# A change to a kernel

A Trainium2 kernel in raw Bass. Each change is traced through the code before it is run; then its result is given, and at the end why.

## The inputs

From the reference program:

~~~python
D_MODEL = 1024
BATCH = 1
SEQ = 256
DEPTH = 2
MIX_WIDTH = D_MODEL
M_HEADS = 4
M_HEAD_DIM = (MIX_WIDTH // 2) // M_HEADS
M_WIDTH = M_HEADS * M_HEAD_DIM
A_HEADS = 8
A_HEAD_DIM = (MIX_WIDTH - M_WIDTH) // A_HEADS
A_WIDTH = A_HEADS * A_HEAD_DIM
D_FF = 4 * D_MODEL
CONV_WIDTH = 5
M_CHUNK = 64
DILATED_PATTERNS = ((128, 1), (512, 4), (2048, 16))
BAND_BLOCK = 64
ROPE_THETA = 10000.0
NORM_EPS = 1e-6
NEG_INF = -1e30
IN_SPLITS = (M_WIDTH, M_WIDTH, M_WIDTH, M_WIDTH, 2 * M_HEADS, 2 * M_HEADS, A_WIDTH, A_WIDTH, A_WIDTH)
IN_WIDTH = 4 * M_WIDTH + 4 * M_HEADS + 3 * A_WIDTH
N_MIXERS = 2
POOL_WINDOWS = (2, 4, 8, 16)
POOL_GROUPS = len(POOL_WINDOWS)
POOL_GROUP_DIM = D_MODEL // POOL_GROUPS
N_HEADS = 16
N_KV_GROUPS = 4
HEADS_PER_GROUP = N_HEADS // N_KV_GROUPS
HEAD_DIM = D_MODEL // N_HEADS
Q_DIM = N_HEADS * HEAD_DIM
KV_DIM = N_KV_GROUPS * HEAD_DIM
N_BRANCHES = 3
IN_PROJ_DIM = Q_DIM + 2 * N_BRANCHES * KV_DIM + N_BRANCHES * N_HEADS
CMP_STRIDE = 16
def setup_inputs(seed=0):
    out = dict(first_inputs(seed))
    for name, value in second_inputs(seed + 1).items():
        if name != "x":
            out[name + "_2"] = value
    return out
def setup_inputs(seed=0):
    import zlib
    import numpy as np
    out = dict(_drawn_inputs(seed))
    spreads = {}
    factors = {'gate_i_b': 8.0,
     'head_norm_g': 3.848,
     'nsa_pe_k_2': 8.0,
     'nsa_w1_k_2': 3.085,
     'nsa_w2_k_2': 3.171,
     'nsa_pe_v_2': 3.909}
    for name, (base, spread) in spreads.items():
        noise = np.random.default_rng([zlib.crc32(name.encode()), seed]).standard_normal(out[name].shape)
        drawn = base * np.exp(spread * noise) if base else spread * noise
        out[name] = __import__('jax').numpy.asarray(drawn.astype(out[name].dtype))
    for name, factor in factors.items():
        out[name] = (out[name] * factor).astype(out[name].dtype)
    return out
~~~

## The kernel

This version passes the check below. Parts that the changes do not touch are left out, as marked.

~~~python
import math
from contextlib import ExitStack
import numpy as np
import concourse.bass as bass
from concourse import mybir
F32 = mybir.dt.float32
F32R = mybir.dt.float32r
I32 = mybir.dt.int32
ALU = mybir.AluOpType
ACT = mybir.ActivationFunctionType
AX = mybir.AxisListType
P = 128
S = 256
D = 1024
KB = D // P
# ... lines 16 to 19 left out
ALPHA = (2 * 2) ** 0.25
N_EXP = 8
FE = 3584
FF2 = 2816
def constants():
    parts, at = [], {}
    n = 0
    def add(name, a):
# ... lines 28 to 30 left out
        parts.append(a)
# ... lines 32 to 59 left out
    for g, w in enumerate((2, 4, 8, 16)):
# ... lines 61 to 66 left out
    return at, np.concatenate(parts, axis=1), pool.reshape(P, -1)
class Op:
    def __init__(self, eng, fn, waits, part):
        self.eng, self.fn, self.waits, self.part = eng, fn, waits, part
        self.used = self.own = False
        self.extra = 0
        self.unit = None
        self.sem = self.value = None
class Mark:
    def __init__(self, sem, value):
        self.sem, self.value = sem, value
class End:
# ... lines 79 to 84 stand in the diff
        self.parts = ["first"]
        self.part = "first"
        self.q = {}
        self.last = {}
        self.dcount = {}
        self.ends = []
    def enter(self, part):
        self.part = part
        self.parts.append(part)
        self.last = {}
    def end(self, name, eng):
        m = End(name, eng)
        self.ends.append(m)
        return m
# ... lines 99 to 105 stand in the diff
            ws.append(prev)
        for w in ws:
            if isinstance(w, Op):
                w.used = True
        op = Op(eng, fn, ws, self.part)
        if own is not None:
            op.sem, op.value, op.own = own[0], own[1], True
        self.q.setdefault((self.part, eng), []).append(op)
        if chain:
            self.last[eng] = op
        return op
    def pe(self, fn, *w, own=None):
        return self.add("tensor", fn, w, False, own)
    def v(self, fn, *w):
        return self.add("vector", fn, w, True)
    def a(self, fn, *w):
        return self.add("scalar", fn, w, True)
    def dma(self, eng, sem, out, in_, *w):
        n = self.dcount[sem] = self.dcount.get(sem, 0) + 16
        self.add(eng, lambda e: e.dma_start(out, in_).then_inc(sem, 16), w, False)
        return Mark(sem, n)
    def number(self):
        count = {}
        after = {}
        for part in self.parts:
            side = part[1] if isinstance(part, tuple) else None
            if side is None or side == 0:
                base = dict(count)
            ends = {}
# ... lines 135 to 141 stand in the diff
                        n += 1
                        op.sem, op.value = self.sems[eng], n
                ends[eng] = n
                if side is not None:
                    after[(part, eng)] = (ops[-1], n)
            if side == 1:
                for eng in ends:
                    hi = max(ends[eng], first_ends[eng])
                    for p in ((part[0], 0), part):
                        op, n = after[(p, eng)]
                        op.extra = hi - n
                    ends[eng] = hi
            elif side == 0:
                first_ends = dict(ends)
            count = ends
            for m in self.ends:
                if m.part == (part[0] if side is not None else part):
                    m.sem, m.value = self.sems[m.eng], count.get(m.eng, 0)
    def emit(self, e, eng, part, seen):
        for op in self.q.get((part, eng), []):
            if op.unit is not None and op.unit >= self.n_units:
# ... lines 163 to 171 left out
            if ins is not None and (op.used or op.own):
                ins.then_inc(op.sem, 1 + op.extra)
class Banks:
    def __init__(self, psum, numbers):
        self.psum, self.numbers, self.n = psum, numbers, 0
        self.free = {}
    def take(self):
        b = self.numbers[self.n % len(self.numbers)]
        self.n += 1
        return b, self.psum[:, b, :], self.free.get(b)
    def give(self, b, *ops):
        self.free[b] = ops[-1]
def build(nc, d, out, tables):
    at, cons_cols, pool_cols = tables
    with ExitStack() as ctx:
        def sem(name):
            return ctx.enter_context(nc.semaphore(name))
        def sb(name, cols, dt=F32, rows=P):
            return ctx.enter_context(nc.sbuf_tensor(name, [rows, cols], dt))
        q = Queues(nc, {e: sem(f"s_{e}") for e in ("tensor", "vector", "scalar")})
        psum = ctx.enter_context(nc.psum_tensor("psum", [P, 8, 512], F32))
# ... lines 193 to 198 left out
        X = sb("X", 2 * D)[:].rearrange("p (t n) -> p t n", t=2)
        XTH = sb("XTH", KB * S, F32R)[:].rearrange("p (k s) -> p k s", k=KB)
        XTL = sb("XTL", KB * S, F32R)[:].rearrange("p (k s) -> p k s", k=KB)
        HTH = sb("HTH", 8 * S, F32R)[:].rearrange("p (b j s) -> p b j s", b=2, j=4)
        HTL = sb("HTL", 8 * S, F32R)[:].rearrange("p (b j s) -> p b j s", b=2, j=4)
        SML = sb("SML", 512)
        AR = sb("AR", 16416)
        flag = sb("flag", N_EXP, I32)
# ... lines 207 to 209 left out
        s_hi, s_lo, s_use = sem("s_hi"), sem("s_lo"), sem("s_use")
# ... lines 211 to 224 left out
        unit_n = [0]
        AHEAD = 2
        def split(u):
# ... lines 228 to 230 left out
            def hi(e):
# ... lines 232 to 235 left out
                return e.activation(HI[:, h:h + n], ring[:, r:r + n], ACT.Copy)
# ... lines 237 to 243 left out
            loaded = Mark(s_ring[u % NSLOT], 16 * (u // NSLOT + 1))
            used = Mark(s_use, u - NHL + 1)
            q.add("scalar", hi, (loaded, used), False, own=(s_hi, u + 1)).unit = u
            q.add("vector", lo, (Mark(s_hi, u + 1),), False, own=(s_lo, u + 1)).unit = u
        def unit(src, k, n):
            u = unit_n[0]
            unit_n[0] += 1
            if u == len(units):
                units.append((src, k, n))
# ... lines 253 to 255 left out
            split(u + AHEAD)
            h = (u % NHL) * UNIT
            view = lambda t: t[:, h:h + k * n].rearrange("p (k n) -> p k n", k=k)
            return view(HI), view(LO), Mark(s_lo, u + 1), (s_use, u + 1)
        def group3(out_ap, trios, start, stop):
            def go(e):
                n, m = 0, 3 * len(trios)
                for lh, ll, rh, rl in trios:
                    for a, b in ((lh, rh), (lh, rl), (ll, rh)):
                        ins = e.matmul(out_ap, lhsT=a, rhs=b, start=start and n == 0,
                                       stop=stop and n == m - 1)
# ... lines 267 to 273 stand in the diff
            ops = []
            for k0 in range(0, KB, kk):
                hv, lv, mk, own = unit(
                    w[k0 * P:(k0 + kk) * P, a:b].rearrange("(k p) n -> p k n", p=P), kk, n)
# ... lines 278 to 284 stand in the diff
                        ready, mk, fr if k0 == 0 else None, own=own if t == nt - 1 else None))
            return [(bk[0], bk[1][:, 0:n], o) for bk, o in zip(banks, ops)]
        def gemm_rows(w, a, kb, hb, nt, acc, start, stop, ready):
            for k0 in range(0, kb, 2):
                hv, lv, mk, own = unit(
                    w[a + k0 * P:a + (k0 + 2) * P, :].rearrange("(k p) n -> p k n", p=P), 2, D)
                for t in range(nt):
                    ts = slice(t * P, t * P + P)
                    for nh in range(2):
                        bk = acc[t * 2 + nh]
                        ns = slice(nh * 512, nh * 512 + 512)
                        first = start and k0 == 0
                        o = q.pe(group3(psum[:, bk, :], [
                            (HTH[:, hb, k0 + k, ts], HTL[:, hb, k0 + k, ts], hv[:, k, ns],
                             lv[:, k, ns]) for k in range(2)], first, stop and k0 + 2 == kb),
                            ready, mk, acc_free[bk] if first else None,
                            own=own if (t, nh) == (nt - 1, 1) else None)
# ... lines 302 to 304 left out
        def bcast(src, n):
            i = bc_n[0] % 2
            bc_n[0] += 1
            dst = bcs[:, i * D:i * D + n]
            mark = q.dma("gpsimd", s_bc[i], dst, src.partition_broadcast(P), bc_free[i])
            return i, dst, mark
        def bdone(i, op):
            bc_free[i] = op
        m_x = q.dma("sync", s_x, X, d["x"][0].rearrange("(t p) n -> p t n", p=P))
# ... lines 314 to 329 left out
        B4 = Banks(psum, [0, 1, 2, 3])
        BA = [4, 5, 6, 7]
        acc_free = [None] * 8
        def mms(b, out_ap, pairs, *waits, start=True, stop=True):
            def go(e):
                for n, (l, r) in enumerate(pairs):
                    ins = e.matmul(out_ap, lhsT=l, rhs=r, start=start and n == 0,
                                   stop=stop and n == len(pairs) - 1)
                return ins
            return q.pe(go, *waits)
        def bc3(ap, n, axis=2):
            a = ap.unsqueeze(axis)
            sh = list(a.shape)
            sh[axis] = n
            return a.to_broadcast(sh)
        def to_cols(src, dst, nblk, ready):
            op = None
            for tt in range(2):
                for k0 in range(0, nblk, 4):
                    b, bank, fr = B4.take()
                    def go(e, bank=bank, tt=tt, k0=k0):
                        for j in range(4):
                            ins = e.transpose(bank[:, j * P:(j + 1) * P], src(tt, k0 + j), ident)
                        return ins
                    t = q.pe(go, ready, fr, m_c)
                    pv = bank.rearrange("p (k s) -> p k s", k=4)
                    op = q.v(lambda e, pv=pv, k0=k0, tt=tt: e.tensor_copy(dst(k0, 4, tt), pv), t)
                    B4.give(b, op)
            return op
        def split_cols(src, ready, gain=None):
# ... lines 360 to 362 left out
            for tt in range(2):
                for k0 in range(0, KB, 4):
                    b, bank, fr = B4.take()
                    def go(e, bank=bank, tt=tt, k0=k0):
                        for j in range(4):
                            ins = e.transpose(bank[:, j * P:(j + 1) * P], src(tt, k0 + j), ident)
                        return ins
                    t = q.pe(go, ready[tt] if isinstance(ready, list) else ready, fr, m_c)
                    pv = bank.rearrange("p (k s) -> p k s", k=4)
                    xh = XTH[:, k0:k0 + 4, tt * P:(tt + 1) * P]
                    xl = XTL[:, k0:k0 + 4, tt * P:(tt + 1) * P]
                    if gain is not None:
                        tmp = AR[:, 2048 + (n % 2) * 512:2560 + (n % 2) * 512]
                        g3 = tmp.rearrange("p (k s) -> p k s", k=4)
                        t = q.v(lambda e, pv=pv, k0=k0, g3=g3: e.tensor_tensor(
                            g3, pv, bc3(gain[:, k0:k0 + 4], P), ALU.mult), t, m_p, tfree[n % 2])
                        B4.give(b, t)
                        pv = g3
                    h = q.a(lambda e, xh=xh, pv=pv: e.activation(xh, pv, ACT.Copy), t)
                    op = q.v(lambda e, xh=xh, xl=xl, pv=pv: e.tensor_tensor(
                        xl, pv, xh.bitcast(F32), ALU.subtract), h)
                    if gain is None:
# ... lines 385 to 389 left out
        def rstd_of(src, n, eps, tmp, r, *ready):
            ss = sm(1)
            o = q.a(lambda e: e.activation(tmp, src, ACT.Square, accum_out=ss), *ready)
# ... lines 393 to 396 left out
        def rms_cols(gain, ready):
            ops = []
            rows = AR[:, 0:2048].rearrange("p (t n) -> p t n", t=2)
            for tt in range(2):
                r = sm(1)
                o = rstd_of(X[:, tt, :], D, 1e-6, rows[:, tt, :], r, ready)
                ops.append(q.v(lambda e, tt=tt, r=r: e.tensor_scalar(
                    rows[:, tt, :], X[:, tt, :], r, None, ALU.mult), o))
            return split_cols(lambda tt, k: rows[:, tt, k * P:(k + 1) * P], ops, gain)
        def layer_norm(i, j, ready):
            gi, g, mg = bcast(d["ln_g_2"][i, j], D)
            bi, b, mb = bcast(d["ln_b_2"][i, j], D)
            op = ready
            for tt in range(2):
                x = X[:, tt, :]
                s1, mu, r = sm(1), sm(1), sm(1)
                q.v(lambda e, x=x, s1=s1: e.tensor_reduce(s1, x, AX.X, ALU.add), ready)
# ... lines 414 to 421 left out
        def x_cols(ready):
            return split_cols(lambda tt, k: X[:, tt, k * P:(k + 1) * P], ready)
        def rope(src, dst, nh, cos, sin, tmp, *ready):
            s1, s2 = src[:, :, 0:32], src[:, :, 32:64]
            o1, o2 = dst[:, :, 0:32], dst[:, :, 32:64]
            t = tmp[:, 0:nh * 64].rearrange("p (h c) -> p h c", h=nh)
            cb, nb = bc3(cos, nh, 1), bc3(sin, nh, 1)
            q.v(lambda e: e.tensor_tensor(o1, s1, cb, ALU.mult), *ready)
            q.v(lambda e: e.tensor_tensor(o2, s2, cb, ALU.mult))
            q.v(lambda e: e.tensor_tensor(t[:, :, 0:32], s2, nb, ALU.mult))
            last = q.v(lambda e: e.tensor_tensor(t[:, :, 32:64], s1, nb, ALU.mult))
            q.v(lambda e: e.tensor_tensor(o1, o1, t[:, :, 0:32], ALU.subtract))
            op = q.v(lambda e: e.tensor_tensor(o2, o2, t[:, :, 32:64], ALU.add))
            return last, op
        def project_out(w, yt_ready, alpha):
            op = None
            for nh in range(2):
                for tt, (k, bank, o) in enumerate(gemm_cols(w, nh * 512, nh * 512 + 512, 2, yt_ready)):
                    xs = X[:, tt, nh * 512:nh * 512 + 512]
                    op = q.v(lambda e, xs=xs, bank=bank: e.scalar_tensor_tensor(
                        xs, xs, alpha, bank, ALU.mult, ALU.add), o)
# ... lines 443 to 449 stand in the diff
            def up(c):
# ... lines 451 to 457 stand in the diff
                    B4.give(k, op)
                    parts.append(op)
                    if not second:
                        op = q.v(lambda e, g=g: e.tensor_tensor(g, g, g, ALU.mult), op)
# ... lines 462 to 468 stand in the diff
                        B4.give(k, op)
                        hh[(c, tt)] = op
            def turn(c):
                a, n = chunks[c]
                hb = c % 2
                nb = n // P
                for tt in range(nt):
                    b, bank, fr = B4.take()
                    def go(e, bank=bank, tt=tt):
                        for j in range(nb):
                            ins = e.transpose(bank[:, j * P:(j + 1) * P],
                                              GS[:, hb, tt, j * P:(j + 1) * P], ident)
                        return ins
                    t = q.pe(go, hh[(c, tt)], fr)
                    pv = bank[:, 0:n].rearrange("p (j s) -> p j s", j=nb)
                    xh = HTH[:, hb, 0:nb, tt * P:(tt + 1) * P]
                    xl = HTL[:, hb, 0:nb, tt * P:(tt + 1) * P]
                    h = q.a(lambda e, xh=xh, pv=pv: e.activation(xh, pv, ACT.Copy), t, ht_free[hb])
                    op = q.v(lambda e, xh=xh, xl=xl, pv=pv: e.tensor_tensor(
                        xl, pv, xh.bitcast(F32), ALU.subtract), h)
                    B4.give(b, op)
                hh_free[hb] = t
                ht[c] = op
            def down(c):
                a, n = chunks[c]
                o = gemm_rows(wd, a, n // P, c % 2, nt, acc, c == 0, c == nc_ - 1, ht[c])
                ht_free[c % 2] = o
# ... lines 496 to 507 stand in the diff
        def residual(alpha, last):
            op = None
            for tt in range(2):
                for nh in range(2):
                    b = BA[tt * 2 + nh]
                    xs = X[:, tt, nh * 512:nh * 512 + 512]
                    op = q.v(lambda e, xs=xs, b=b: e.scalar_tensor_tensor(
                        xs, xs, alpha, psum[:, b, :], ALU.mult, ALU.add), last)
                    acc_free[b] = op
            return op
        def softmax_block(bank, nk, nh, mask, cnt, scale, W, fr_b, o):
            pv = bank.rearrange("p (h k) -> p h k", h=nh)
            w3 = W.rearrange("p (h k) -> p h k", h=nh)
            mx, l = sm(nh), sm(nh)
            rd = q.v(lambda e: e.scalar_tensor_tensor(w3, pv, scale, bc3(mask, nh, 1),
                                                      ALU.mult, ALU.add), o, fr_b)
            q.v(lambda e: e.tensor_reduce(mx, w3, AX.X, ALU.max))
            o = q.v(lambda e: e.tensor_tensor(w3, w3, bc3(mx, nk), ALU.subtract))
            o = q.a(lambda e: e.activation(W, W, ACT.Exp), o)
            if cnt is not None:
                o = q.v(lambda e: e.tensor_tensor(w3, w3, bc3(cnt, nh, 1), ALU.mult), o)
            o = q.v(lambda e: e.tensor_reduce(l, w3, AX.X, ALU.add), o)
            return rd, o, l
        def transposed_block(blocks, PT, o, fr_pt):
            b, bank, fr = B4.take()
            nb = len(blocks)
            def go(e):
                for i, src in enumerate(blocks):
                    ins = e.transpose(bank[:, i * P:(i + 1) * P], src, ident)
                return ins
            t = q.pe(go, o, fr)
            c = q.a(lambda e: e.activation(PT[:, 0:nb * P], bank[:, 0:nb * P], ACT.Copy), t, fr_pt)
            B4.give(b, c)
            return t, c
        def attention(nblk, qT, kz, v, mask, causal, W4, PT2, obanks, ready):
            res = [[sm(2 * nblk), None] for _ in range(2)]
# ... lines 544 to 546 left out
            def weigh(n):
                qt, b = todo[n]
                nk = P if (causal and qt == 0) else S
                L = res[qt][0]
                k, bank, fr = B4.take()
                o = mms(k, bank[:, 0:2 * nk], [(qT[:, b, qt * P:(qt + 1) * P],
                                                kz(b)[:, :, 0:nk])], ready, fr)
# ... lines 554 to 560 left out
                o = q.v(lambda e: e.tensor_reduce(nm, w3, AX.X, ALU.max, negate=True))
# ... lines 562 to 572 left out
            def gather(n):
                qt, b = todo[n]
                kt = probs[n][1]
                for h in range(2):
# ... lines 577 to 580 left out
                    last = mms(ob, psum[:, ob, col:col + 64],
                               [(PT[:, (h * kt + i) * P:(h * kt + i + 1) * P], v(i, head))
                                for i in range(kt)], turned[n], acc_free[ob])
                ptfree[n % 2] = last
                res[qt][1] = last
# ... lines 586 to 593 left out
        def hybrid(l, ready):
            w_in = d["w_in"][l]
            xr = rms_cols(PR("n1g")[:, l * KB:(l + 1) * KB], ready)
# ... lines 597 to 618 left out
            def project(part):
                for tt, (k, bank, o) in enumerate(
                        gemm_cols(w_in, part * 512, part * 512 + 512, 2, xr)):
                    c = q.a(lambda e, tt=tt, bank=bank: e.activation(
                        raw[part][:, tt, :], bank, ACT.Copy), o)
                    B4.give(k, c)
                    rop[(part, tt)] = c
            def conv(part):
                for tt in range(2):
                    b, bank, fr = B4.take()
                    def go(e, tt=tt, bank=bank):
# ... lines 630 to 633 left out
                    t = q.pe(go, rop[(part, tt)], fr)
                    c = q.a(lambda e, tt=tt, bank=bank: e.activation(
                        pad[:, part * 4:part * 4 + 4, 2 + tt * P:2 + tt * P + P],
                        bank.rearrange("p (b s) -> p b s", b=4), ACT.Copy), t)
# ... lines 638 to 650 left out
            for tt, (k, bank, o) in enumerate(gemm_cols(w_in, 2048, 2064, 2, xr)):
# ... lines 652 to 657 left out
            ab, ex, ln, LF, CC, BB = (sm(16).rearrange("p (t g) -> p t g", t=2) for _ in range(6))
            o = q.v(lambda e: e.scalar_tensor_tensor(ab, f, -1.0, f, ALU.mult, ALU.max), g_op)
            o = q.a(lambda e: e.activation(ex, ab, ACT.Exp, scale=-1.0), o)
# ... lines 661 to 665 left out
            for tt, (k, bank, o) in enumerate(gemm_cols(w_in, 1024, 1536, 2, xr)):
                mv_op = q.a(lambda e, tt=tt, bank=bank: e.activation(mv[:, tt, :], bank, ACT.Copy), o)
# ... lines 668 to 672 left out
            def cums(e):
                for tt, dr, pairs in ((0, 0, [(up, 0)]), (1, 0, [(on, 0), (up, 1)]),
                                      (1, 1, [(lo, 1)]), (0, 1, [(lo, 0), (on, 1)])):
                    for n, (m, s) in enumerate(pairs):
# ... lines 677 to 685 left out
            for tt, (k, bank, o) in enumerate(gemm_cols(w_in, 1536, 2048, 2, xr)):
# ... lines 687 to 690 left out
            def tr(e, bank=bank):
# ... lines 692 to 694 left out
            o = q.pe(tr, cc_op, fr)
# ... lines 696 to 698 left out
            for qt in range(2):
                for hp in range(2):
# ... lines 701 to 709 left out
                    qs_op = q.a(lambda e, qt=qt, hp=hp, bank=bank: e.activation(
                        qks[:, qt, hp * 512:(hp + 1) * 512], bank, ACT.Copy,
# ... lines 712 to 717 left out
            def weigh(n):
                dr, qt = todo[n]
                k0, k1 = ranges[n]
                nk = k1 - k0
                cbb = BA[dr * 2:dr * 2 + 2]
                if qt == 0:
                    def cb(e):
                        for h in range(4):
                            ins = e.matmul(
                                psum[:, cbb[h // 2], (h % 2) * S:(h % 2) * S + S],
# ... lines 728 to 730 left out
                    cbo[dr] = q.pe(cb, ct_op, acc_free[cbb[0]], acc_free[cbb[1]])
# ... lines 732 to 735 left out
                for hp in range(2):
                    pv = psum[:, cbb[hp], :].rearrange("p (h k) -> p h k", h=2)
                    acc_free[cbb[hp]] = q.v(lambda e, hp=hp, pv=pv: e.tensor_tensor(
                        w3[:, hp * 2:hp * 2 + 2, :], pv[:, :, k0:k1],
                        bc3(mask[:, qt, k0:k1], 2, 1), ALU.add), cbo[dr], wf[n % 2])
                o = q.v(lambda e: e.tensor_reduce(nm, w3, AX.X, ALU.max, negate=True))
# ... lines 742 to 748 left out
            def turn(n):
                dr, qt = todo[n]
                k0, k1 = ranges[n]
                W, w3, en, o3 = logw[n]
                kt = (k1 - k0) // P
                den, ad = sm(4), sm(4)
                qv = qks[:, qt, :].rearrange("p (h k) -> p h k", h=4)
                for h in range(4):
                    w_op = q.v(lambda e, h=h: e.scalar_tensor_tensor(
                        w3[:, h, :], w3[:, h, :], 1.0, qv[:, h, k0:k1], ALU.mult, ALU.mult,
# ... lines 759 to 763 left out
                for hp in range(0, 4, 2):
# ... lines 765 to 768 left out
                    cs.append(c)
                wf[n % 2] = t
                turned[n] = cs
            def gather(n):
                dr, qt = todo[n]
                k0, k1 = ranges[n]
                kt = (k1 - k0) // P
                en = logw[n][2]
                ob, bank, fr = B4.take()
                for hp in range(0, 4, 2):
                    PT = PT2[:, hp // 2, :]
                    for h in (hp, hp + 1):
                        o = mms(ob, bank[:, h * P:(h + 1) * P],
                                [(PT[:, ((h - hp) * kt + i) * P:((h - hp) * kt + i + 1) * P],
                                  mv[:, k0 // P + i, h * P:(h + 1) * P]) for i in range(kt)],
# ... lines 784 to 803 left out
            for dst, c0 in ((aq, 2064), (ak, 2576)):
                for tt, (k, bank, o) in enumerate(gemm_cols(w_in, c0, c0 + 512, 2, xr)):
                    rd, aop = rope(bank.rearrange("p (h c) -> p h c", h=8),
                                   dst[:, tt, :].rearrange("p (h c) -> p h c", h=8), 8,
# ... lines 808 to 810 left out
            for tt, (k, bank, o) in enumerate(gemm_cols(w_in, 3088, 3600, 2, xr)):
                av_op = q.a(lambda e, tt=tt, bank=bank: e.activation(av[:, tt, :], bank, ACT.Copy), o)
                B4.give(k, av_op)
            mlstm(3)
            qt_op = to_cols(lambda tt, k: aq[:, tt, k * P:(k + 1) * P],
                            lambda k0, nb, tt: qT[:, k0:k0 + nb, tt * P:(tt + 1) * P], 4, aop)
            q.v(lambda e: e.memset(kz, 0.0), qs_op)
            for tt in range(2):
                b, bank, fr = B4.take()
                def go(e, tt=tt, bank=bank):
# ... lines 821 to 824 left out
                t = q.pe(go, aop, fr)
                pv = bank.rearrange("p (k s) -> p k s", k=4)
                q.v(lambda e, tt=tt, pv=pv: e.tensor_copy(
                    kz[0:64, :, 0, tt * P:(tt + 1) * P], pv[0:64]), t)
                kz_op = q.v(lambda e, tt=tt, pv=pv: e.tensor_copy(
                    kz[64:128, :, 1, tt * P:(tt + 1) * P], pv[64:128]))
# ... lines 831 to 833 left out
            for qt in range(2):
# ... lines 835 to 838 left out
                q.v(lambda e, tm=tm, ss=ss: e.tensor_reduce(ss, tm, AX.X, ALU.add))
# ... lines 840 to 848 left out
            res = attention(4, qT, lambda b: kz[:, b, :, :], lambda i, h: av[:, i, h * 64:h * 64 + 64],
                            C2("mask_a"), False, W4, PT2, [[BA[0]], [BA[2]]], [kz_op, av_op])
            for qt in range(2):
                L, last = res[qt]
                ob = (BA[0], BA[2])[qt]
                q.v(lambda e, L=L: e.reciprocal(L, L), last)
                y_op = q.v(lambda e, L=L, ob=ob, qt=qt: e.tensor_tensor(
                    Y[:, qt, 512:1024].rearrange("p (h c) -> p h c", h=8),
                    psum[:, ob, :].rearrange("p (h c) -> p h c", h=8), bc3(L, 64), ALU.mult), last)
                acc_free[ob] = y_op
            yt = split_cols(lambda tt, k: Y[:, tt, k * P:(k + 1) * P], y_op)
            xo = project_out(d["w_out"][l], yt, 1.0)
            xr = rms_cols(PR("n2g")[:, l * KB:(l + 1) * KB], xo)
            last = network(2, [(c * 512, 512) for c in range(8)], d["w_up"][l], 0, d["w_down"][l],
                           BA, xr)
            return residual(1.0, last)
        def final_rms(ready):
            gi, g, mg = bcast(d["final_g"], D)
            for tt in range(2):
                r = sm(1)
                rstd_of(X[:, tt, :], D, 1e-6, TMP, r, ready)
                op = q.v(lambda e, tt=tt, r=r: e.scalar_tensor_tensor(
                    X[:, tt, :], X[:, tt, :], r, g, ALU.mult, ALU.mult), mg)
            bdone(gi, op)
            return op
        def pool_layer(ready):
            si, sc, ms = bcast(d["pool_scale_2"][0], D)
            pm = AR[:, 4608:6656].rearrange("p (t g s) -> p t g s", t=2, g=4)
            mk = q.dma("gpsimd", s_p, AR[:, 4608:6656], d["poolm"], ready)
            PX = AR[:, 2048:4096].rearrange("p (k s) -> p k s", k=8)
            pw = AR[:, 6656:8704].rearrange("p (g n) -> p g n", g=8)
            mk2 = q.dma("gpsimd", s_c, pw, d["pool_w_2"][0].rearrange("g (c p) n -> p (g c) n", p=P),
                        ready)
            for kp in range(4):
                b, bank, fr = B4.take()
                def go(e, kp=kp, bank=bank):
                    for h in range(2):
                        k = kp * 2 + h
                        for jt in range(2):
                            ins = e.matmul(bank[:, h * S:(h + 1) * S],
                                           lhsT=X[:, jt, k * P:(k + 1) * P], rhs=pm[:, jt, k // 2, :],
                                           start=jt == 0, stop=jt == 1)
                    return ins
                o = q.pe(go, ready, mk, fr)
# ... lines 893 to 895 left out
            for tt in range(2):
                for nh in range(2):
                    b, bank, fr = B4.take()
                    def go(e, tt=tt, nh=nh, bank=bank):
                        for gg in range(2):
                            g = nh * 2 + gg
# ... lines 902 to 906 left out
                    o = q.pe(go, c, mk2, fr)
                    t = AR[:, 4096:4608]
                    xs = X[:, tt, nh * 512:nh * 512 + 512]
                    r = q.v(lambda e, bank=bank, t=t, nh=nh: e.tensor_tensor(
                        t, bank, sc[:, nh * 512:nh * 512 + 512], ALU.mult), o, ms)
                    B4.give(b, r)
                    op = q.v(lambda e, xs=xs, t=t: e.scalar_tensor_tensor(
                        xs, xs, ALPHA, t, ALU.mult, ALU.add))
# ... lines 915 to 917 left out
            chunks = [(c * 512, min(512, FF2 - c * 512)) for c in range(6)]
            last = network(2, chunks, d["ffn_w_gu_2"][0], FF2, d["ffn_w_down_2"][0], BA, xc)
            return layer_norm(0, 1, residual(ALPHA, last))
        def nsa(ready):
            xc = x_cols(ready)
# ... lines 923 to 946 left out
            for nh in range(2):
                for tt, (k, bank, o) in enumerate(gemm_cols(w_in, nh * 512, nh * 512 + 512, 2, xc)):
                    rd, q_op = rope(bank.rearrange("p (h c) -> p h c", h=8),
                                    Q[:, tt, nh * 512:nh * 512 + 512].rearrange("p (h c) -> p h c", h=8),
                                    8, C2("cos")[:, tt, :], C2("sin")[:, tt, :], TM[:, 0:512], o)
                    B4.give(k, rd)
            for tt, (k, bank, o) in enumerate(gemm_cols(w_in, 1024, 1536, 2, xc)):
                for kind in range(2):
                    for h in range(2):
                        c_op = q.a(lambda e, kind=kind, h=h, tt=tt, bank=bank: e.activation(
                            dup(KCD[kind][:, tt, :])[:, :, h, :],
                            bank[:, kind * 256:kind * 256 + 256].rearrange("p (g c) -> p g c", g=4),
                            ACT.Copy), o)
                B4.give(k, c_op)
            qt_op = to_cols(lambda tt, k: Q[:, tt, k * P:(k + 1) * P],
                            lambda k0, nb, tt: qT[:, k0:k0 + nb, tt * P:(tt + 1) * P], 8,
                            [q_op, c_op])
            for kind, a in enumerate((1536, 2048)):
                for tt, (k, bank, o) in enumerate(gemm_cols(w_in, a, a + 512, 2, xc)):
# ... lines 966 to 973 left out
            for tt, (k, bank, o) in enumerate(gemm_cols(w_in, 2560, 2608, 2, xc)):
# ... lines 975 to 977 left out
            for kind in range(2):
                for tt in range(2):
                    b, bank, fr = B4.take()
                    def go(e, kind=kind, tt=tt, bank=bank):
# ... lines 982 to 985 left out
                    t = q.pe(go, c_op, fr)
                    pv = bank.rearrange("p (g s) -> p g s", g=4)
                    q.v(lambda e, kind=kind, tt=tt, pv=pv: e.tensor_copy(
                        CB[kind][0:64, :, tt * P:(tt + 1) * P], pv[0:64]), t)
                    if tt == 0:
                        cb_op = q.v(lambda e, kind=kind, pv=pv: e.tensor_copy(
                            CB[kind][64:128, :, 0:P - 1], pv[64:128, :, 1:P]))
                    else:
                        cb_op = q.v(lambda e, kind=kind, pv=pv: e.tensor_copy(
                            CB[kind][64:128, :, P - 1:S - 1], pv[64:128]))
                    B4.give(b, cb_op)
            for kind in range(2):
                q.v(lambda e, kind=kind: e.memset(KZ[kind], 0.0), qt_op)
                for tt in range(2):
                    b, bank, fr = B4.take()
                    def go(e, kind=kind, tt=tt, bank=bank):
# ... lines 1002 to 1005 left out
                    t = q.pe(go, k_op, fr)
                    pv = bank.rearrange("p (k s) -> p k s", k=4)
                    q.v(lambda e, kind=kind, tt=tt, pv=pv: e.tensor_copy(
                        KZ[kind][0:64, :, 0, tt * P:(tt + 1) * P], pv[0:64]), t)
                    kz_op = q.v(lambda e, kind=kind, tt=tt, pv=pv: e.tensor_copy(
                        KZ[kind][64:128, :, 1, tt * P:(tt + 1) * P], pv[64:128]))
# ... lines 1012 to 1015 left out
            for kind, (w1n, w2n, pen) in enumerate((("nsa_w1_k_2", "nsa_w2_k_2", "pek"),
# ... lines 1017 to 1023 left out
                def go(e, kind=kind, w1=w1, bank=bank, pe_=pe_):
# ... lines 1025 to 1035 left out
                o = q.pe(go, cb_op, mk, fr, m_p, own=own1)
# ... lines 1037 to 1047 left out
                if kind == 0:
# ... lines 1049 to 1056 left out
                    def tr(e, bank=bank):
# ... lines 1058 to 1061 left out
                    t = q.pe(tr, o, fr)
# ... lines 1063 to 1112 left out
            for kind in range(2):
                res = attention(8, qT, lambda b, kind=kind: KZ[kind][:, b // 2, :, :],
                                lambda i, h, kind=kind: V[kind][:, i, (h // 4) * 64:(h // 4) * 64 + 64],
                                C2("mask_f"), True, W4, PT2, [BA[0:2], BA[2:4]],
                                [kz_op, v_op] if kind == 0 else y_op)
                for qt in range(2):
                    L, last = res[qt]
                    q.v(lambda e, L=L: e.reciprocal(L, L), last)
# ... lines 1121 to 1123 left out
                    for hb in range(2):
                        ob = BA[qt * 2 + hb]
                        tm = TM[:, 0:512].rearrange("p (h c) -> p h c", h=8)
                        r = q.v(lambda e, L=L, ob=ob, hb=hb, tm=tm: e.tensor_tensor(
                            tm, psum[:, ob, :].rearrange("p (h c) -> p h c", h=8),
                            bc3(L[:, hb * 8:hb * 8 + 8], 64), ALU.mult), last)
                        acc_free[ob] = r
# ... lines 1131 to 1134 left out
            xo = project_out(d["nsa_w_out_2"][0], yt, ALPHA)
            return layer_norm(1, 0, xo)
        A_ = lambda a, n: AR[:, a:a + n]
        YA = A_(0, 2048).rearrange("p (t n) -> p t n", t=2)
# ... lines 1139 to 1145 left out
        PL = A_(6144, 2 * 2 * S).rearrange("p (b t n) -> p b t n", b=2, t=2)
        PW = A_(7168, 2 * S).rearrange("p (t n) -> p t n", t=2)
        PB = A_(7680, 2 * 2 * S).rearrange("p (b t n) -> p b t n", b=2, t=2)
        YE = A_(8704, 2048).rearrange("p (t n) -> p t n", t=2)
        def route(ready):
            xc = x_cols(ready)
            for tt, (k, bank, o) in enumerate(gemm_cols(d["moe_router_2"][0], 0, 8, 2, xc)):
# ... lines 1153 to 1155 left out
            for tt in range(2):
# ... lines 1157 to 1167 left out
                q.v(lambda e, m=m, tt=tt: e.tensor_reduce(RK[:, tt, :], m, AX.X, ALU.add))
                q.v(lambda e, tt=tt: e.tensor_scalar(SEL[:, tt, :], RK[:, tt, :], 1.5, None, ALU.is_lt))
                mx, s = sm(1), sm(1)
                q.v(lambda e, lg=lg, mx=mx: e.tensor_reduce(mx, lg, AX.X, ALU.max))
# ... lines 1172 to 1176 left out
                q.v(lambda e, tt=tt, s=s: e.tensor_reduce(s, CMB[:, tt, :], AX.X, ALU.add))
# ... lines 1178 to 1181 left out
            def cum(e, bank=bank):
                e.matmul(bank[:, 0:8], lhsT=C("strict"), rhs=SEL[:, 0, :], start=True, stop=True)
                e.matmul(bank[:, 8:16], lhsT=C("ones"), rhs=SEL[:, 0, :], start=True, stop=False)
                e.matmul(bank[:, 8:16], lhsT=C("strict"), rhs=SEL[:, 1, :], start=False, stop=True)
                e.matmul(bank[:, 16:24], lhsT=C("ones"), rhs=SEL[:, 0, :], start=True, stop=False)
                return e.matmul(bank[:, 16:24], lhsT=C("ones"), rhs=SEL[:, 1, :], start=False,
                                stop=True)
            o = q.pe(cum, o, fr)
            q.v(lambda e, bank=bank: e.tensor_copy(
                POS, bank[:, 0:16].rearrange("p (t n) -> p t n", t=2)), o)
            f_op = q.v(lambda e, bank=bank: e.tensor_scalar(
                flag[0:1, :], bank[0:1, 16:24], P + 0.5, None, ALU.is_gt))
# ... lines 1194 to 1207 stand in the diff
                    for tt in range(2):
# ... lines 1209 to 1256 stand in the diff
                B4.free[b] = ends
                acc_free[b] = ends
            return ends
        op = hybrid(0, m_x)
        op = hybrid(1, op)
        op = final_rms(op)
        op = pool_layer(op)
# ... lines 1264 to 1270 stand in the diff
            for side in range(2):
                unit_n[0], B4.n = state
                B4.free = {b: ends for b in range(8)}
                for b in range(8):
                    acc_free[b] = ends
                q.enter((f"expert{x}", side))
                expert(x, side + 1, ends)
# ... lines 1278 to 1286 stand in the diff
            i = u % NSLOT
            q.dma("sync", s_ring[i], ring[:, i * UNIT:i * UNIT + k * n].rearrange(
                "p (k n) -> p k n", k=k), src, Mark(s_lo, u - NSLOT + 1))
        q.dma("sync", s_out, out.rearrange("b (t p) n -> p (b t) n", p=P), X, op)
        q.n_units = len(units)
        q.number()
        block = ctx.enter_context(nc.Block())
        def run(eng, e):
            seen = {}
            branches = eng in ("tensor", "vector", "scalar")
            q.emit(e, eng, "first", seen)
            if branches:
                e.wait_ge(f_op.sem, f_op.value)
                many = [e.value_load(flag[0:1, x:x + 1]) for x in range(N_EXP)]
                for x in range(N_EXP):
                    sides = [dict(seen), dict(seen)]
                    with e.If(many[x] > 0):
                        q.emit(e, eng, (f"expert{x}", 1), sides[1])
                    with e.Else():
                        q.emit(e, eng, (f"expert{x}", 0), sides[0])
                    seen = {k: min(sides[0].get(k, 0), sides[1].get(k, 0)) for k in sides[0]}
            q.emit(e, eng, "last", seen)
# ... lines 1309 to 1311 left out
        def _(e):
            run("sync", e)
        @block.tensor
        def _(e):
            run("tensor", e)
        @block.vector
        def _(e):
            run("vector", e)
        @block.scalar
        def _(e):
            run("scalar", e)
        @block.gpsimd
        def _(e):
            run("gpsimd", e)
def arrange(inputs):
    at, cons, pool = constants()
    a = {k: np.ascontiguousarray(np.asarray(v)) for k, v in inputs.items()}
    def cols(x, n):
        return np.ascontiguousarray(x.reshape(2, KB, P).transpose(2, 0, 1).reshape(P, n))
    arrays = {k: a[k] for k in (
        "x", "w_in", "head_norm_g", "w_out", "w_up", "w_down", "final_g", "ln_g_2", "ln_b_2",
        "pool_w_2", "pool_scale_2", "nsa_w_in_2", "nsa_w1_k_2", "nsa_w2_k_2", "nsa_w1_v_2",
        "nsa_w2_v_2", "nsa_w_out_2", "ffn_w_gu_2", "ffn_w_down_2", "moe_router_2", "moe_w_gu_2",
        "moe_w_down_2")}
    arrays["n1g"] = cols(a["norm1_g"], 16)
    arrays["n2g"] = cols(a["norm2_g"], 16)
    arrays["cw"] = np.ascontiguousarray(
        a["conv_w"].reshape(2, 5, KB, P).transpose(3, 0, 2, 1).reshape(P, 80))
# ... lines 1340 to 1357 left out
~~~

## The check

Each version is built for the chip and then run in the instruction-level simulator with its race detector on. The run must end, and the outputs must be finite and agree with the reference within bounds. A version can fail by a data race, a semaphore race, a deadlock, NaN or inf, wrong values, a read of memory that it has not written, or a refusal by the build. The simulator fills memory that was never written with NaN and refuses most reads of bytes that still belong to an earlier tile.

## Change 1, to the kernel above

~~~diff
--- before.py
+++ after.py
@@ -79,6 +79,8 @@
     def __init__(self, part, eng):
         self.part, self.eng = part, eng
         self.sem = self.value = None
+def flat(w):
+    return [v for u in w for v in flat(u)] if isinstance(w, (list, tuple)) else [w]
 class Queues:
     def __init__(self, nc, sems):
         self.nc, self.sems = nc, sems
@@ -99,7 +101,7 @@
     def add(self, eng, fn, waits, chain, own=None):
         ws = []
         for w in waits:
-            ws += list(w) if isinstance(w, (list, tuple)) else [w]
+            ws += flat(w)
         ws = [w for w in ws if w is not None]
         prev = self.last.get(eng)
         if chain and prev is not None:
@@ -135,7 +137,7 @@
             for eng in ("tensor", "vector", "scalar"):
                 n = base.get(eng, 0)
                 ops = [o for o in self.q.get((part, eng), []) if not o.own]
-                if side is not None:
+                if ops:
                     ops[-1].used = True
                 for op in ops:
                     if op.used:
@@ -267,7 +269,7 @@
                         n += 1
                 return ins
             return go
-        def gemm_cols(w, a, b, nt, ready):
+        def gemm_cols(w, a, b, nt, ready, swap=0):
             n = b - a
             kk = 4 if n > 256 else 8
             banks = [B4.take() for _ in range(nt)]
@@ -278,7 +280,7 @@
                 ops = []
                 for t in range(nt):
                     _, bank, fr = banks[t]
-                    ts = slice(t * P, t * P + P)
+                    ts = slice((t ^ swap) * P, (t ^ swap) * P + P)
                     ops.append(q.pe(group3(bank[:, 0:n], [
                         (XTH[:, k0 + k, ts], XTL[:, k0 + k, ts], hv[:, k, :], lv[:, k, :])
                         for k in range(kk)], k0 == 0, k0 + kk == KB),
@@ -443,7 +445,7 @@
                     B4.give(k, op)
             return op
         GS = AR[:, 4096:6144].rearrange("p (b t n) -> p b t n", b=2, t=2)
-        def network(nt, chunks, wu, second, wd, acc, ready, last_mid=None):
+        def network(nt, chunks, wu, second, wd, acc, ready, swap=0, mid=None):
             nc_ = len(chunks)
             hh_free, ht_free = [None, None], [None, None]
             hh, ht = {}, {}
@@ -451,7 +453,8 @@
                 a, n = chunks[c]
                 hb = c % 2
                 parts = []
-                for tt, (k, bank, o) in enumerate(gemm_cols(wu, a, a + n, nt, ready)):
+                for tt, (k, bank, o) in enumerate(
+                        gemm_cols(wu, a, a + n, nt, ready, swap)):
                     g = GS[:, hb, tt, 0:n]
                     f = ACT.Silu if second else ACT.Relu
                     op = q.a(lambda e, g=g, bank=bank, f=f: e.activation(g, bank, f), o, hh_free[hb])
@@ -462,7 +465,7 @@
                         hh[(c, tt)] = op
                 if second:
                     for tt, (k, bank, o) in enumerate(
-                            gemm_cols(wu, second + a, second + a + n, nt, ready)):
+                            gemm_cols(wu, second + a, second + a + n, nt, ready, swap)):
                         g = GS[:, hb, tt, 0:n]
                         op = q.v(lambda e, g=g, bank=bank: e.tensor_tensor(g, g, bank, ALU.mult),
                                  o, parts[tt])
@@ -496,12 +499,12 @@
                 return o
             for c in range(nc_):
                 up(c)
+                if mid is not None and c in mid:
+                    mid[c]()
                 if c >= 1:
                     turn(c - 1)
                 if c >= 2:
                     down(c - 2)
-                if c == 2 and last_mid is not None:
-                    last_mid()
             turn(nc_ - 1)
             down(nc_ - 2)
             return down(nc_ - 1)
@@ -1194,14 +1197,16 @@
             B4.give(k, f_op)
             q.v(lambda e: e.memset(YA, 0.0))
             return f_op
-        def prepare(x):
+        pl_done = {}
+        def lists(x):
             xb = x % 2
             for tt in range(2):
                 q.v(lambda e, tt=tt: e.tensor_scalar(
                     PL[:, xb, tt, :], C("iota"), POS[:, tt, x:x + 1], SEL[:, tt, x:x + 1],
                     ALU.is_equal, ALU.mult))
-                s_op = q.v(lambda e, tt=tt: e.tensor_scalar(
+                pl_done[x] = q.v(lambda e, tt=tt: e.tensor_scalar(
                     PW[:, tt, :], PL[:, xb, tt, :], CMB[:, tt, x:x + 1], None, ALU.mult))
+        def turn_lists(x, *ready):
             b, bank, fr = B4.take()
             def tr(e):
                 for st in range(2):
@@ -1209,48 +1214,74 @@
                         ins = e.transpose(bank[:, (st * 2 + tt) * P:(st * 2 + tt + 1) * P],
                                           PW[:, tt, st * P:(st + 1) * P], ident)
                 return ins
-            t = q.pe(tr, s_op, fr)
-            op = q.v(lambda e: e.tensor_copy(
-                PB[:, xb, :, :], bank.rearrange("p (t n) -> p t n", t=2)), t)
+            t = q.pe(tr, pl_done[x], fr)
+            op = q.a(lambda e: e.activation(
+                PB[:, x % 2, :, :], bank.rearrange("p (t n) -> p t n", t=2), ACT.Copy), t, *ready)
             B4.give(b, op)
-        def expert(x, nt, ready):
-            xb = x % 2
-            for k0 in range(0, KB, 4 // nt):
-                kn = 4 // nt
+        def fetch(x, st, half, *ready):
+            hs = slice(half * P, half * P + P)
+            for k0 in range(0, KB, 4):
                 b, bank, fr = B4.take()
                 def go(e, k0=k0, bank=bank):
-                    for j in range(kn):
+                    for j in range(4):
                         for tt in range(2):
-                            ins = e.matmul(bank[:, j * nt * P:(j + 1) * nt * P],
+                            ins = e.matmul(bank[:, j * P:(j + 1) * P],
                                            lhsT=X[:, tt, (k0 + j) * P:(k0 + j + 1) * P],
-                                           rhs=PL[:, xb, tt, 0:nt * P], start=tt == 0, stop=tt == 1)
+                                           rhs=PL[:, x % 2, tt, st * P:(st + 1) * P],
+                                           start=tt == 0, stop=tt == 1)
                     return ins
-                t = q.pe(go, fr, ready)
-                pv = bank.rearrange("p (k s) -> p k s", k=kn)
-                xh, xl = XTH[:, k0:k0 + kn, 0:nt * P], XTL[:, k0:k0 + kn, 0:nt * P]
+                t = q.pe(go, fr, *ready)
+                pv = bank.rearrange("p (k s) -> p k s", k=4)
+                xh, xl = XTH[:, k0:k0 + 4, hs], XTL[:, k0:k0 + 4, hs]
                 h = q.a(lambda e, xh=xh, pv=pv: e.activation(xh, pv, ACT.Copy), t)
                 op = q.v(lambda e, xh=xh, xl=xl, pv=pv: e.tensor_tensor(
                     xl, pv, xh.bitcast(F32), ALU.subtract), h)
                 B4.give(b, op)
-            acc = BA if nt == 2 else BA[(x % 2) * 2:(x % 2) * 2 + 2]
-            last = network(nt, [(c * 512, 512) for c in range(7)], d["moe_w_gu_2"][0, x], FE,
-                           d["moe_w_down_2"][0, x], acc, op,
-                           (lambda: prepare(x + 1)) if x + 1 < N_EXP else None)
-            for st in range(nt):
-                for nh in range(2):
-                    ab = acc[st * 2 + nh]
-                    ye = q.a(lambda e, st=st, nh=nh, ab=ab: e.activation(
-                        YE[:, st, nh * 512:nh * 512 + 512], psum[:, ab, :], ACT.Copy), last)
-                    acc_free[ab] = ye
+            return op
+        def scatter(x, st, acc, ready, dst=None):
             for nh in range(2):
+                ns = slice(nh * 512, nh * 512 + 512)
+                ye = q.a(lambda e, nh=nh, ns=ns: e.activation(
+                    YE[:, st, ns], psum[:, acc[nh], :], ACT.Copy), ready)
+                acc_free[acc[nh]] = ye
                 for tt in range(2):
                     b, bank, fr = B4.take()
-                    o = mms(b, bank, [(PB[:, xb, st, tt * P:(tt + 1) * P],
-                                       YE[:, st, nh * 512:nh * 512 + 512]) for st in range(nt)],
+                    o = mms(b, bank, [(PB[:, x % 2, st, tt * P:(tt + 1) * P], YE[:, st, ns])],
                             ye, fr)
-                    y = YA[:, tt, nh * 512:nh * 512 + 512]
-                    r = q.v(lambda e, y=y, bank=bank: e.tensor_tensor(y, y, bank, ALU.add), o)
+                    y = YA[:, tt, ns]
+                    z = y if dst is None else dst[:, tt, ns]
+                    r = q.v(lambda e, y=y, z=z, bank=bank: e.tensor_tensor(z, y, bank, ALU.add), o)
                     B4.give(b, r)
+            return r, o
+        def pair(x):
+            return BA[(x % 2) * 2:(x % 2) * 2 + 2]
+        def expert(x, nt, ready):
+            half = x % 2
+            done = ready
+            if nt == 2:
+                done = [ready, fetch(x, 1, 1 - half, ready)]
+            acc = pair(x) + (pair(x + 1) if nt == 2 else [])
+            free = [ready]
+            before_last = Mark(s_use, unit_n[0])
+            def before():
+                if x > 0:
+                    free.append(scatter(x - 1, 0, pair(x - 1), [ready, before_last])[1])
+                if x + 1 < N_EXP:
+                    lists(x + 1)
+            def residue():
+                for tt in range(2):
+                    q.v(lambda e, tt=tt: e.scalar_tensor_tensor(
+                        YA[:, tt, :], X[:, tt, :], ALPHA, YA[:, tt, :], ALU.mult, ALU.add))
+            mid = {0: before}
+            if x + 1 < N_EXP:
+                mid[1] = lambda: turn_lists(x + 1, *free)
+                mid[6 if nt == 2 else 2] = lambda: fetch(x + 1, 0, 1 - half, pl_done[x + 1])
+            else:
+                mid[2] = residue
+            last = network(nt, [(c * 512, 512) for c in range(7)], d["moe_w_gu_2"][0, x], FE,
+                           d["moe_w_down_2"][0, x], acc, done, half, mid)
+            if nt == 2:
+                scatter(x, 1, pair(x + 1), last)
         def settle(name):
             ends = [q.end(name, "vector"), q.end(name, "scalar"), q.end(name, "tensor")]
             for b in range(8):
@@ -1264,7 +1295,9 @@
         op = nsa(op)
         f_op = route(op)
         f_op.used = True
-        prepare(0)
+        lists(0)
+        turn_lists(0)
+        fetch(0, 0, 0, pl_done[0])
         ends = settle("first")
         for x in range(N_EXP):
             state = unit_n[0], B4.n
@@ -1278,9 +1311,7 @@
             B4.n = 0
             ends = settle(f"expert{x}")
         q.enter("last")
-        for tt in range(2):
-            op = q.v(lambda e, tt=tt: e.scalar_tensor_tensor(
-                X[:, tt, :], X[:, tt, :], ALPHA, YA[:, tt, :], ALU.mult, ALU.add), ends)
+        op, _ = scatter(N_EXP - 1, 0, pair(N_EXP - 1), [ends, Mark(s_use, unit_n[0])], X)
         op = layer_norm(1, 1, op)
         q.part = "first"
         for u, (src, k, n) in enumerate(units):
~~~

### Trace

1. Hunks in order.
- `flat` is new, and `add` now flattens nested wait lists.
- `number` marks the last non-own op of every part, sided or not, as used (s_tensor, s_vector, s_scalar).
- `gemm_cols` gets `swap`, which picks XTH/XTL columns `(t ^ swap) * P`.
- `network` gets `swap` and a dict `mid`, called after `up(c)` and before `turn(c - 1)`.
- `prepare` becomes `lists` (PL, PW on vector) and `turn_lists` (PW to PSUM, PB now written by scalar).
- `fetch` fills one 128-column half of XTH/XTL.
- `scatter` drains a pair of BA banks to YE and adds into YA or `dst`.
- `expert` is rebuilt: the scatter of x-1 and the lists, turn and fetch of x+1 run inside expert x.
- The prologue does lists, turn and fetch of expert 0. The tail scatters expert 7 into X.

2. `flat` and the nested lists. `done = [ready, fetch(...)]` is `[[End, End, End], Op]`. It reaches `q.pe(..., ready, mk, ...)`, where `flat` opens both levels and the None filter follows. `[ends, Mark(...)]` and `*free` take the same route, and each Op inside still gets `w.used = True`.

3. Numbering. In "first" the scalar's last non-own op is the `h` of `fetch(0, ...)`. Were it not counted, the scalar End could fall short; `if ops: ops[-1].used = True` counts it. In a sided part `after` still reads `ops[-1]`, and each engine has ops on both sides. Extras still level both sides to `hi`. The tensor End is a non-own op, so it can precede the final own matmul of the last down unit. Step 5 checks the users of that matmul.

4. XTH halves. Expert 0: half 0, filled in "first". With nt=1, `up` reads half 0 and `mid[2]` writes half 1 for expert 1. With nt=2, `fetch(0,1,1)` fills half 1, t=0 reads half 0 and t=1 reads half 1, and `mid[6]` overwrites half 1 after `up(6)`, the last reader. Expert 3: half 1, swap 1, t=0 reads half 1, t=1 reads half 0. The write waits on `t`, a PE op issued behind those gemms; the Trainium skill's TensorE page says matmuls start and complete in program order. So `h` waiting on `t`, and the vector subtraction waiting on `h`, clear the old readers. The next expert's gemms wait on `ends`, whose vector count covers the fetch.

5. Accumulator banks. `pair(0)` = banks 4, 5; `pair(1)` = 6, 7. Expert 0 with nt=1 leaves its sum in 4, 5. In expert 1, `before` reads 4, 5 after `[ready, before_last]`. Can the last own matmul still be writing? `before_last = Mark(s_use, unit_n[0])` is taken before any unit of expert 1; unit u raises s_use to u+1, so U demands every earlier unit. That covers the gap from step 3, which the Silu of `up(0)`, ahead of the read on scalar, already closes by waiting on a later matmul. With nt=2 in expert 1, acc = 6, 7, 4, 5, and `down(0)` comes at c=2, after `mid[0]` set `acc_free[4]` and `acc_free[5]` to `ye`; `gemm_rows` looks up `acc_free[bk]` when it is called. At the end `scatter(1, 1, [4, 5], last)` drains tile 1, and 6, 7 wait for expert 2. Expert 7: acc = 6, 7 plus 4, 5, where `pair(8)` is `pair(0)`; the tail reads 6, 7 with `Mark(s_use, unit_n[0])`.

6. PL and PW. `lists(x+1)` carries no explicit wait. PW was read by `turn_lists(x)` on PE in expert x-1. The vector chain in this part passes through `up(0)` before the lists, where the `g * bank` multiply waits on `o`, a later matmul, so the old reads are complete. PL slot (x+1)%2 was last read by `fetch(x-1, ...)`, earlier still. `fetch(x+1)` waits on `pl_done[x+1]`, which follows both PL writes by the vector chain. The dict entry is rewritten on side 1, but the lambda for `mid[2]` or `mid[6]` looks it up after that side's `mid[0]`.

7. PB. `turn_lists(x+1)` writes slot (x+1)%2, which `scatter(x-1, 0)` reads in `mid[0]`. The scalar copy waits on `*free`, holding the last `o` of that scatter, and on `t`, behind it on PE. In expert 0 `free` holds only `ready`. In "first" the copy moves from vector to scalar with no extra wait. Could older vector users of that AR range be unordered? `t` waits on `pl_done[0]`, and through it the chained vector ops. ScalarE may read PSUM and write fp32 SBUF.

8. YE and YA. YE[:, 0] is written by `ye`, whose `ready` includes the tensor End, after the old scatter's matmuls. YE[:, 1] waits on `last`, a later PE op. YA additions are vector ops on the chain. At a part entry `self.last = {}` drops the chain; is the first YA access then ordered after the previous part's? The vector op of `up(0)` waits on a gemm that waited on `ends`, with the vector End. YA is zeroed by the memset in `route`.

9. Values. YA takes scatter 0..6 in `mid[0]` of experts 1..7, plus overflow tiles at each nt=2 end. `residue` in expert 7's `mid[2]` makes YA = ALPHA*X + YA once; the tail writes X = YA + bank for both tt and both nh, covering all 2 x 1024 columns. PB layout is st*256 + tt*128, matching `PB[:, x % 2, st, tt * P:...]`. X is overwritten only in the tail, after its fetch readers.

10. B4 banks. `fetch` uses 4 x 128 columns in one bank, each pair of matmuls closed before the next starts, so a `start` clearing bank bits loses no open sum. Every take in the mid calls follows the gives of `up(c)`. Give is the scalar copy in `turn_lists` and the vector subtraction in `fetch`, each the last reader. Side 1 resets `B4.free` and `acc_free` to `ends`.

11. Deadlock. New waits point to ops traced earlier; `before_last` names only units of earlier parts. Unit count does not depend on nt, and `mid` calls add none, so the ring order on sync is unchanged. NHL and the body of `emit` are left out, but the diff does not touch them. Closure variables in the new lambdas are either bound as defaults or are names that are not rebound later.

12. Weighing. No fault was found in halves, banks, lists, sums or waits. The riskiest new access is the scalar read of `pair(x - 1)` in the next part, since the tensor End can miss the last own matmul; `before_last = Mark(s_use, unit_n[0])` asks for it, and the Silu of `up(0)`, ahead of the read on scalar, already waits on a later matmul. Next is overwriting XTH while the expert runs, closed by `t` in PE order. The forecast is that the version passes, with remaining doubt in the unseen lines of `emit`.

Verdict before the run: it passes the check (chance of passing: 86 in 100).

### Result

The version passed the check.

## Why change 1 passed

A near version failed with a data race:

~~~text
RaceCondition: Single-core race (core 0)
READ(XTL) without proper synchronization with prior op WRITE(XTL) which is DVE instruction #989, but this READ is only synchronized with DVE instructions through #988.
Prior Instruction I-23470 : DVE TensorTensor wait:S[s_vector]>=831 out=[dt.float32r@XTL_set+1024:[[2048, 128], [256, 4], [1, 128]]] in=[dt.float32@psum_set+1024:[[4096, 128], [1, 512]], dt.float32@XTH_set+1024:[[2048, 128], [256, 4], [1, 128]]] op=AluOpType.subtract 
[cut]
~~~

From that version to this one:

~~~diff
--- before.py
+++ after.py
@@ -138,5 +138,5 @@
                 n = base.get(eng, 0)
                 ops = [o for o in self.q.get((part, eng), []) if not o.own]
-                if side is not None:
+                if ops:
                     ops[-1].used = True
                 for op in ops:
@@ -1263,7 +1263,8 @@
             acc = pair(x) + (pair(x + 1) if nt == 2 else [])
             free = [ready]
+            before_last = Mark(s_use, unit_n[0])
             def before():
                 if x > 0:
-                    free.append(scatter(x - 1, 0, pair(x - 1), ready)[1])
+                    free.append(scatter(x - 1, 0, pair(x - 1), [ready, before_last])[1])
                 if x + 1 < N_EXP:
                     lists(x + 1)
@@ -1311,5 +1312,5 @@
             ends = settle(f"expert{x}")
         q.enter("last")
-        op, _ = scatter(N_EXP - 1, 0, pair(N_EXP - 1), ends, X)
+        op, _ = scatter(N_EXP - 1, 0, pair(N_EXP - 1), [ends, Mark(s_use, unit_n[0])], X)
         op = layer_norm(1, 1, op)
         q.part = "first"
~~~

The easiest place to break is the hand-over of XTH/XTL from `fetch(0, 0, 0, pl_done[0])` in "first" to the first gemms of expert 0. They wait on `ends`, and the vector End takes its value from `count`, which counts only ops marked used. The last vector op of "first" is the subtraction into `xl` for k0 = 4. Nothing in "first" waits on it: `B4.give(b, op)` marks nothing, and `B4.free` is then replaced by `ends`.

The near version marked the last op only under `if side is not None:`, which skips "first". Its message fits: `XTL_set+1024` is 4 * 256 columns, half 0, and `psum_set+1024` is the start of bank 2. The READ was synchronized only through #988, one short of #989. The message names no reader; it is likely a gemm of expert 0.

`if ops: ops[-1].used = True` gives that subtraction an increment and raises the End. The rule comes from the code: an End covers an engine's tail only if the last non-own op is counted. The older kernel also ended "first" with an unmarked vector op, the copy into PB, but PB was read only after expert 0's networks, whose waits reach later vector ops. That kernel ran no fetch in "first".

On a chip. No chip run of this version is shown, and a pass in the simulator leaves that open.

The trace in hindsight. The forecast was right, but the deciding hand-over was closed for the wrong engine. Step 3 quotes the right line, then says "Were it not counted, the scalar End could fall short". False: the last scalar op `h` is waited on by the vector subtraction, so `add` already marks it used. The uncounted op is that vector subtraction. Step 4 rests on it with "whose vector count covers the fetch"; for the fetch in "first" this is true only through the line in `number`, which the step does not name.

Step 12 ranks the read of `pair(x - 1)` as riskiest; the near run reports XTL instead. The bank, half, PB-slot and column counts in steps 4 to 10 recount correctly. The simulator's pass settles the doubt about unseen `emit` lines only for the paths it ran.

To carry over. When new work is added at the end of a part whose end mark counts only ops that something waits on, check for each engine that the last op is counted before the next part reads what it wrote.
